# A change to a kernel

A Trainium2 kernel in raw Bass. Each change is traced through the code before it is run; then its result is given, and at the end why.

## The inputs

From the reference program:

~~~python
D_MODEL = 1024
BATCH = 1
SEQ = 512
DEPTH = 1
MIX_WIDTH = D_MODEL
MLSTM_WIDTH = MIX_WIDTH // 2
ATTN_WIDTH = MIX_WIDTH - MLSTM_WIDTH
MLSTM_HEADS = 4
MLSTM_HEAD_DIM = MLSTM_WIDTH // MLSTM_HEADS
MLSTM_QKV_BLOCK = 4
MLSTM_CONV = 5
MLSTM_CHUNK = 64
ATTN_HEAD_DIM = 64
ATTN_HEADS = ATTN_WIDTH // ATTN_HEAD_DIM
DILATED_PATTERNS = ((128, 1), (512, 4), (2048, 16))
ATTN_BLOCK = 64
REL_BUCKETS = 32
REL_MAX_DIST = 1024
N_EXPERTS = 16
EC_CAPACITY_FACTOR = 2
D_FF_EXPERT = 2 * D_MODEL
NORM_EPS = 1e-6
N_MOD = 6
PROJ_WIDTHS = (MLSTM_WIDTH, MLSTM_WIDTH, MLSTM_HEADS, MLSTM_HEADS, MLSTM_HEADS, MLSTM_HEADS,
               ATTN_WIDTH, ATTN_WIDTH, ATTN_WIDTH)
PROJ_TOTAL = sum(PROJ_WIDTHS)
DEPTH_2 = 2
N_META = 16
CHUNK = 128
PAD = (-N_META) % CHUNK
RET_HEADS = 4
RET_DK = 48
RET_DV = 96
RET_QK = RET_HEADS * RET_DK
RET_W = RET_HEADS * RET_DV
POOL_WINDOWS = (2, 4, 8, 16)
POOL_GROUP = 64
POOL_W = len(POOL_WINDOWS) * POOL_GROUP
FOX_HEADS = 6
FOX_DH = 64
def setup_inputs(seed=0):
    out = dict(first_inputs(seed))
    for name, value in second_inputs(seed + 1).items():
        if name != "x":
            out[name + "_2"] = value
    return out
def setup_inputs(seed=0):
    import zlib
    import numpy as np
    out = dict(_drawn_inputs(seed))
    spreads = {}
    factors = {'b_ada': 2.781,
     'norm1_g': 7.167,
     'conv_b': 5.921,
     'b_igate': 8.0,
     'mlstm_norm_g': 8.0,
     'mlstm_skip': 8.0,
     'q_norm_g': 8.0,
     'k_norm_g': 8.0,
     'rel_bias': 4.047,
     'norm2_g': 7.776,
     'b_router': 8.0,
     'ln_emb_g_2': 5.21,
     'ln_emb_b_2': 5.007,
     'ret_gn_g_2': 8.0,
     'ln1_g_2': 3.84,
     'ln1_b_2': 3.758,
     'ln2_g_2': 4.111,
     'ln2_b_2': 3.891}
    for name, (base, spread) in spreads.items():
        noise = np.random.default_rng([zlib.crc32(name.encode()), seed]).standard_normal(out[name].shape)
        drawn = base * np.exp(spread * noise) if base else spread * noise
        out[name] = jnp.asarray(drawn.astype(out[name].dtype))
    for name, factor in factors.items():
        out[name] = (out[name] * factor).astype(out[name].dtype)
    return out
~~~

## The kernel

This version passes the check below. Parts that the changes do not touch are left out, as marked.

~~~python
import math
from contextlib import ExitStack
import numpy as np
import concourse.bass as bass
from concourse import mybir
F32 = mybir.dt.float32
FR = mybir.dt.float32r
ALU = mybir.AluOpType
ACT = mybir.ActivationFunctionType
AX_X = mybir.AxisListType.X
P = 128
S = 512
D = 1024
KC = D // P
TT = S // P
SLOT = 4096
NSLOT = 6
MH, MD = 4, 128
AH, AD = 8, 64
TAPS = 5
NE, CAP, DFE = 16, 64, 2048
EPS1 = 1e-6
ROW_ADA, ROW_N1, ROW_C, ROW_N2, ROW_CW, ROW_CB, ROW_MG, ROW_SK, ROW_QG, ROW_KG = 0, 48, 56, 64, 72, 92, 96, 100, 104, 105
FIRST = 64
ROWS_A = 106
GROUP = 37
ROWS_B = 16 + 2 * GROUP
DIFFS = 2 * S - 1
ARENA = 24800
META = 16
L2 = S + META
LAYERS = 2
RH, RK, RV = 4, 48, 96
FH, FD = 6, 64
# ... lines 35 to 56 left out
    def count(self, stage, i=None):
        return self.start + (self.first[stage] + (self.size[stage] if i is None else i + 1))
# ... lines 59 to 63 left out
    def take(self, eng, banks, filled, stage, i):
        n = self.first[stage] + i
        eng.wait_ge(filled, self.start + (n + 1))
        return banks[(n + (self.start if self.base else 0)) % len(banks)]
def program(nc, a, out):
    with ExitStack() as ctx:
        def sb(name, shape):
            return ctx.enter_context(nc.sbuf_tensor(name, shape, F32))
        def sem(name):
            return ctx.enter_context(nc.semaphore(name))
        vpsum = ctx.enter_context(nc.psum_tensor("vpsum", [P, 4, 512], F32))
        apsum = ctx.enter_context(nc.psum_tensor("apsum", [P, 4, 512], F32))
        vbank = [vpsum[:, i, :] for i in range(4)]
        abank = [apsum[:, i, :] for i in range(4)]
        with ExitStack() as names:
            ring = names.enter_context(nc.sbuf_tensor("ring", [P, NSLOT, SLOT], F32))
            arena = names.enter_context(nc.sbuf_tensor("arena", [P, ARENA], F32))
        with ExitStack() as names:
            ring_r = names.enter_context(nc.sbuf_tensor("ring_r", [P, NSLOT, SLOT], F32))
            first_r = names.enter_context(nc.sbuf_tensor("first_r", [P, KC * S], F32))
# ... lines 84 to 92 left out
        def region(start, n, pattern, **kw):
            return arena[:, start:start + n].rearrange(pattern, **kw)
        R0 = 0
        xtok = region(R0, TT * D, "p (t d) -> p t d", t=TT)
        hT = region(R0, KC * S, "p (c t) -> p c t", c=KC)
        yT = region(R0, KC * S, "p (c t) -> p c t", c=KC)
        R1 = R0 + 4096
        xm = region(R1, MH * (S + 4), "p (c t) -> p c t", c=MH)
        htok = region(R1, TT * S, "p (t c) -> p t c", t=TT)
        R2 = R1 + MH * (S + 4)
        sigo = region(R2, MH * S, "p (c t) -> p c t", c=MH)
        R3 = R2 + MH * S
        xT = region(R3, KC * S, "p (c t) -> p c t", c=KC)
        sq = region(R3 + 4096, KC * S, "p (c t) -> p c t", c=KC)
# ... lines 107 to 132 stand in the diff
            return W[:, d, start:start + width]
        shared = sb("shared", [P, 2176])
        def share(start, n, pattern=None, rows=P, **kw):
            part = shared[0:rows, start:start + n]
            return part.rearrange(pattern, **kw) if pattern else part
        head_ones, flip = share(0, P), share(128, P)
        rowsA, rowsB = share(256, P, rows=ROWS_A), share(384, P, rows=ROWS_B)
# ... lines 140 to 151 left out
        ident = sb("ident", [P, P])
        ones = sb("ones", [P, P])
        colsA = sb("colsA", [P, ROWS_A])
# ... lines 155 to 161 left out
        wraw = sb("wraw", [P, 3, MH, 4])
        bmask = sb("bmask", [P, 32])
        qg8 = sb("qg8", [P, 1])
        ast = sb("ast", [P, 4, 4])
        hst = sb("hst", [P, 3, 16])
        den = sb("den", [P, 2, 2])
        bvec_d = nc.dram_tensor("bvec_d", (AH, DIFFS), F32, kind="Internal").ap()
        x_d = nc.dram_tensor("x_d", (P, KC * S), F32, kind="Internal").ap()
        btab = arena[0:33, R3 + 6144 + 1024:R3 + 6144 + 1024 + DIFFS]
        bvec = arena[0:AH, R3 + 6144 + 0:R3 + 6144 + DIFFS]
        bval = sb("bval", [33, AH])
        def mod_stages(lo, hi):
            return [st for i in range(lo, hi) for st in [(f"modrow{i}", 1), (f"modcol{i}", 1)]]
        def first_mods():
            return [(name, 1) for name in ("modrow0", "modrow1", "modcol0", "modrow2", "modcol1", "modrow3", "modcol2", "modcol3")]
# ... lines 177 to 199 stand in the diff
        loaded = [sem(f"loaded{i}") for i in range(NSLOT)]
        mod_used = sem("mod_used")
        vecA_in, vecB_in, x_in, gate_in, wraw_in, bias_in = sem("vecA_in"), sem("vecB_in"), sem("x_in"), sem("gate_in"), sem("wraw_in"), sem("bias_in")
        pool_const, dve_const = sem("pool_const"), sem("dve_const")
        dve_step, act_step = sem("dve_step"), sem("act_step")
# ... lines 205 to 213 stand in the diff
        h_high, h_low1, in_high, in_low = sem("h_high"), sem("h_low1"), sem("in_high"), sem("in_low")
        h_used, qk_scaled, h_normed, wgate_in, wgate_done, h2_scaled = sem("h_used"), sem("qk_scaled"), sem("h_normed"), sem("wgate_in"), sem("wgate_done"), sem("h2_scaled")
        wgate_rows = arena[:, 24336:24336 + KC * 16].rearrange("p (c n) -> p c n", c=KC)
        y_high, y_low, out_high, out_low = sem("y_high"), sem("y_low"), sem("out_high"), sem("out_low")
# ... lines 218 to 222 left out
        def row_used(i):
            return v_filled, V.count(f"modrow{i}")
        q_used, k_used, v_used = (v_filled, V.count("aqT")), (v_filled, V.count("akT")), (a_filled, A.count(f"av{TT - 1}"))
        xm_used, o_used = (v_filled, V.count("xm")), (a_filled, A.count("sigo"))
# ... lines 227 to 229 left out
        SLOT_OF = {name: place % NSLOT for name, place, _ in LOADS}
# ... lines 231 to 243 left out
        f_hi, f_lo = chunks(ring_r[:, 3, :]), chunks(first_r[:, :])
        y_hi = chunks(ring_r[:, 0, :])
# ... lines 246 to 301 left out
        EXPERT = D * DFE
# ... lines 303 to 369 left out
        FOX = [(pr, i) for pr in range(FP) for i in (TT, 0, 1, 2, 3)]
# ... lines 371 to 410 left out
        def unit_part(l, n, high, of=wring_r):
            words = unit_rows(n) * sum(cols for _, _, cols, _ in UNITS[n])
            return of[:, unit_slot(l, n), HALF2 * high:HALF2 * high + words]
        def unit_view(l, n, high, of=wring_r):
# ... lines 415 to 441 left out
        def _(sp):
# ... lines 443 to 467 left out
            def layer_unit(l, n):
                slot, at = unit_slot(l, n), 0
# ... lines 470 to 478 left out
                rows = unit_rows(n)
# ... lines 480 to 494 left out
        def _(pool):
# ... lines 496 to 503 left out
            pool.affine_select(out=bmask[:], in_=bmask[:], compare_op=ALU.is_ge, fill=0.0,
                               base=0, pattern=[[-4, 32]], channel_multiplier=1).then_inc(pool_const, 1)
            pool.wait_ge(pool_const, 6)
            pool.affine_select(out=bmask[:], in_=bmask[:], compare_op=ALU.is_ge, fill=0.0,
                               base=3, pattern=[[4, 32]], channel_multiplier=-1).then_inc(pool_const, 1)
            for i, nm in enumerate(("w_q_blk", "w_k_blk", "w_v_blk")):
                pool.dma_start(wraw[:, i, :, :], a[nm][0].rearrange("(h g) i j -> (g i) h j", h=MH)).then_inc(wraw_in, 16)
# ... lines 511 to 514 left out
                    for d in range(2):
                        pool.tensor_copy(wgate[:, :, k, 32 * q + 4 * d:32 * q + 4 * d + 4], wgate_rows[:, :, 8 * d + 4 * k:8 * d + 4 * k + 4]).then_inc(wgate_done, 1)
            def input_low(i):
# ... lines 518 to 537 stand in the diff
                if h % 4 < 2:
                    pool.wait_ge(loaded[at], 16 * NTH[f"out{i}"])
                    pool.wait_ge(*OUT_HIGH_FREE[i])
                    pool.tensor_copy(high.bitcast(FR), src).then_inc(out_high, 1)
# ... lines 542 to 548 stand in the diff
                    if jt < TT - 1:
                        pool.wait_ge(factor_done, 2 * ((TT - 1) * (u // TT) + jt) + d + 1)
                    else:
                        pool.wait_ge(a_freed, A.count(f"rows{u // TT}", d))
                    diagonal = E[:, u % 2, d, jt * P:jt * P + P]
# ... lines 554 to 581 left out
            def link(ins):
                steps[0] += 1
                ins.then_inc(pool_step, 1)
                pool.wait_ge(pool_step, steps[0])
            for l in range(LAYERS):
                for g in range(4):
                    r = 64 * (g % 2)
                    offset = l * (4 * 64 * 64) + g * 64 * 64
# ... lines 590 to 605 left out
                low, high, full = slice(0, 64), slice(64, 128), slice(0, 128)
# ... lines 607 to 624 left out
        def _(act):
# ... lines 626 to 635 left out
            def take(stage, i=0):
                return A.take(act, abank, a_filled, stage, i)
# ... lines 638 to 645 left out
            def input_high(i):
                at = SLOT_OF[f"in{i}"]
# ... lines 648 to 694 left out
            for t in range(TT):
                act.activation(av[:, t, :], take(f"av{t}")[:, :], ACT.Copy).then_inc(a_freed, 1)
# ... lines 697 to 702 left out
            for c in range(MH):
                act.activation(sigo[:, c, :], take("sigo", c)[:, :], ACT.Sigmoid).then_inc(a_freed, 1)
            act.wait_ge(m_done, 2)
# ... lines 706 to 728 stand in the diff
                               scale=1.0 if c < MH else 1.0 / math.sqrt(MD)).then_inc(a_freed, 1)
            act.wait_ge(gneg_done, 1)
            steps = 2
            for h in range(MH):
                for jt in range(TT):
                    u = h * TT + jt
                    for d in range(2):
                        b = take(f"rows{h}", d)
                        if u >= 2 and d == 0:
                            act.wait_ge(weight_done, u - 1)
                        elif u >= 2:
                            act.wait_ge(v_freed, V.count(f"score{(u - 2) // TT}", (u - 2) % TT))
                        lo, hi = (jt * P, S) if d == 0 else (0, jt * P + P)
                        r = 36 * d + h
                        diag = slice(jt * P, jt * P + P)
                        act.activation(E[:, u % 2, d, diag], b[:, diag], ACT.Relu, scale=-1.0,
                                       bias=gneg[:, jt, r:r + 1]).then_inc(act_step, 1)
# ... lines 746 to 753 left out
            for h in range(MH):
                for t in range(TT):
# ... lines 756 to 759 left out
                    act.activation(rms1[:, n % 4 * P:n % 4 * P + P], htok[:, t, h * P:h * P + P], ACT.Square,
                                   accum_out=hst[:, 0, 4 * h + t:4 * h + t + 1]).then_inc(hsq_done, 1)
# ... lines 762 to 777 left out
            def token_rows(i):
                b = take("h2tok", i)
                rows = h2tok[:, i // 2, :].rearrange("p (c q) -> p q c", c=KC)[:, 64 * (i % 2):64 * (i % 2) + 64, :]
# ... lines 781 to 844 left out
            for l in range(LAYERS):
                VLl, ALl = VL.layer(l), AL.layer(l)
                def take(stage, i=0):
                    return ALl.take(act, apair, a_filled, stage, i)
# ... lines 849 to 918 left out
                def heads_out(pr):
                    act.wait_ge(fo_filled, FP * l + pr + 1)
                    act.activation(mix_hi[:, 5 + pr, 0:S].bitcast(FR), abank[3][:, :], ACT.Copy).then_inc(m_high, 1)
                    act.wait_ge(turnM_filled, (FU + 1) * (FP * l + pr + 1))
                    act.activation(mix_hi[:, 5 + pr, S:L2].bitcast(FR), abank[2][:, 2 * P:2 * P + META], ACT.Copy).then_inc(m_high, 1)
                for u, (pr, i) in enumerate(FOX):
# ... lines 925 to 929 left out
                    for e in range(2):
                        act.wait_ge(v_freed, VLl.count(f"fs{u}", e))
                        x = flog[0:n, u % 2, e, 0:w]
                        act.activation(x, x, ACT.Exp, bias=ast[0:n, 2 * (u % 2) + e, 0:1], scale=-1.0,
                                       accum_out=ast[0:n, 2 * (u % 2) + e, 2:3]).then_inc(fprob_done, 1)
# ... lines 935 to 970 left out
        def _(dve):
            steps = [0]
            def link(ins):
                steps[0] += 1
                ins.then_inc(dve_step, 1)
                dve.wait_ge(dve_step, steps[0])
            def take(stage, i=0):
                return V.take(dve, vbank, v_filled, stage, i)
# ... lines 979 to 987 left out
            dve.memset(xm[:, :, 0:2], 0.0).then_inc(dve_const, 1)
            dve.memset(xm[:, :, S + 2:S + 4], 0.0).then_inc(dve_const, 1)
            for c in range(KC):
                dve.tensor_copy(xT[:, c, :], take("xT", c)[:, :]).then_inc(v_freed, 1)
            dve.tensor_copy(colsA[:, 0:FIRST], take("colsA")[:, 0:FIRST]).then_inc(v_freed, 1)
            dve.wait_ge(silu_c, 1)
            dve.tensor_copy(cs32[:], cs[:].rearrange("p (c o) -> p c o", o=1).broadcast_to([P, KC, 32])).then_inc(cs_ready, 1)
# ... lines 995 to 1001 stand in the diff
                dve.tensor_tensor(mod[:, f], take(f"modcol{i}")[:, 0:4], colsA[:, f], ALU.add).then_inc(v_freed, 1)
            def modulation(lo, hi):
                for i in range(lo, hi):
                    mod_row(i)
                    mod_col(i)
            dve.wait_ge(a_freed, A.count("ms1"))
            link(dve.reciprocal(rms1[:], rms1[:]))
# ... lines 1009 to 1022 left out
            def stream_low(c):
                dve.wait_ge(h_high, c + 1)
                dve.wait_ge(h_used, c + 1)
                dve.tensor_tensor(f_lo[:, c, :].bitcast(FR), hT[:, c, :], f_hi[:, c, :], ALU.subtract).then_inc(h_low1, 1)
            for c in range(KC):
                dve.tensor_scalar(hT[:, c, :], hT[:, c, :], g1s[:, c:c + 1], mod[:, c:c + 1], ALU.mult, ALU.add).then_inc(h_done, 1)
                if c >= 1:
                    stream_low(c - 1)
            dve.wait_ge(gate_in, 16 * 4)
            for k in range(2):
                dve.tensor_scalar(gates[0:40, k, :], take("gates", k)[0:40, :], bgate[:, k:k + 1], None, ALU.add).then_inc(v_freed, 1)
# ... lines 1034 to 1047 stand in the diff
            dve.memset(gates[0:40, 4, :], 0.0)
            dve.memset(negM[:], 0.0)
            link(dve.memset(gates[0:40, 2, :], 1.0))
            for q, way in ((0, 1), (32, -1)):
                rows = slice(q, q + 8)
                Bc = gates[rows, 4, ::way]
                link(dve.tensor_tensor_scan(Bc, gates[rows, 2, ::way], gates[rows, 1, ::way], 0.0, ALU.mult, ALU.add))
            for q, way in ((0, 1), (32, -1)):
                rows = slice(q, q + 8)
                link(dve.tensor_tensor(gates[rows, 3, :], gates[rows, 0, :], gates[rows, 4, :], ALU.subtract))
# ... lines 1058 to 1064 stand in the diff
                x_ = (aq if c < 4 else ak)[:, c % 4, :]
                g_ = qg8[:, 0:1] if c < 4 else colsA[:, ROW_KG:ROW_KG + 1]
                dve.scalar_tensor_tensor(x_, x_, g_, asq[:, c % 4, :], ALU.mult, ALU.mult).then_inc(qk_scaled, 1)
                if c >= 4:
# ... lines 1069 to 1133 stand in the diff
                for jt in range(TT):
                    u = h * TT + jt
                    b = take(f"score{h}", jt)
                    for d in range(2):
                        dve.wait_ge(factor_cut, 2 * u + d + 1)
                        lo, hi = (jt * P, S) if d == 0 else (0, jt * P + P)
                        dve.tensor_tensor(Wt(d, jt), b[:, lo:hi], E[:, u % 2, d, lo:hi], ALU.mult)\
                           .then_inc(weight_done if d == 0 else v_freed, 1)
                for t in range(TT):
# ... lines 1143 to 1150 left out
                    link(dve.reciprocal(den[:, 1, :], den[:, 0, :]))
                    dve.tensor_scalar(hn, vpsum[:, k, 0:MD], den[:, 1, 0:1], None, ALU.mult).then_inc(v_freed, 1)
                    dve.wait_ge(v_freed, V.count(f"hout{h}", 2 * t))
                    dve.scalar_tensor_tensor(hn, vpsum[:, k + 1, 0:MD], den[:, 1, 1:2], hn, ALU.mult, ALU.add).then_inc(v_freed, 1)
                    dve.wait_ge(v_freed, V.count(f"hout{h}", 2 * t + 1))
            dve.wait_ge(hrms_done, 1)
            link(dve.reciprocal(hst[:, 2, :], hst[:, 1, :]))
            for h in range(MH):
                for t in range(TT):
# ... lines 1160 to 1171 stand in the diff
                if h >= 1:
                    output_low(h - 1)
            output_low(MH - 1)
            dve.wait_ge(xre_in, 16)
            for c in range(KC):
                dve.scalar_tensor_tensor(x2[:, c, :], take("mix", c)[:, :], mod[:, 16 + c:17 + c], xre[:, c, :],
                                         ALU.mult, ALU.add).then_inc(v_freed, 1)
            link(dve.scalar_tensor_tensor(g2s[:], mod[:, 32:40], 1.0, colsA[:, ROW_N2:ROW_N2 + 8], ALU.add, ALU.mult))
            dve.wait_ge(a_freed, A.count("ms2"))
# ... lines 1181 to 1293 left out
                def take(stage, i=0):
                    return VLl.take(dve, vpair, v_filled, stage, i)
# ... lines 1296 to 1363 left out
                def heads_out(pr):
                    dve.wait_ge(m_high, MIXES * l + 5 + 2 * pr + 1)
                    dve.tensor_tensor(mix_lo[:, 5 + pr, 0:S].bitcast(FR), abank[3][:, :], mix_hi[:, 5 + pr, 0:S], ALU.subtract).then_inc(fo_freed, 1)
                    dve.wait_ge(m_high, MIXES * l + 5 + 2 * pr + 2)
                    dve.tensor_tensor(mix_lo[:, 5 + pr, S:L2].bitcast(FR), abank[2][:, 2 * P:2 * P + META], mix_hi[:, 5 + pr, S:L2], ALU.subtract).then_inc(turnM_freed, 1)
# ... lines 1369 to 1431 left out
        def _(pe):
            def vclaim(stage, i=0):
                return V.claim(pe, vbank, v_freed, stage, i)
            def aclaim(stage, i=0):
                return A.claim(pe, abank, a_freed, stage, i)
# ... lines 1437 to 1448 left out
            def mod_row(i):
                w = weights(f"ada{i}")
                b = vclaim(f"modrow{i}")
                for c in range(KC):
                    q = 32 * (c % 4)
                    last = pe.matmul(b[q:q + 32, :], cs32[:, c, :], w[:, c, :], start=c < 4, stop=c >= 4)
                last.then_inc(v_filled, 1)
            def mod_col(i):
                b = vclaim(f"modcol{i}")
                pe.wait_ge(v_freed, V.count(f"modrow{i}"))
                for j in range(4):
                    last = pe.matmul(b[:, j:j + 1], mod_buffer(i)[:, j * P:j * P + P], inv32[:], start=True, stop=True)
                last.then_inc(v_filled, 1)
# ... lines 1462 to 1520 left out
            for i in range(3):
                lo, hi = 400 * i, min(400 * i + 400, DIFFS)
# ... lines 1523 to 1536 left out
            for m in range(MH):
                mod_row(4 + m)
                dense(aclaim("sigo", m), w, stream, m, a_filled)
                mod_col(4 + m)
            pe.wait_ge(m_done, 2)
            pe.wait_ge(expm_done, 1)
            for i in range(2):
                b = vclaim("gcol", i)
# ... lines 1545 to 1598 stand in the diff
                    r = 36 * d + h
                    pe.matmul(b[:, :], ident[0:40, r:r + 1].broadcast_to([40, P]), negM[:], start=True, stop=True).then_inc(a_filled, 1)
                for jt in range(TT):
                    b = vclaim(f"score{h}", jt)
                    if jt == 0:
                        pe.wait_ge(a_freed, A.count("qkm"))
                    pe.matmul(b[:, :], km[:, h, jt * P:jt * P + P], qm[:, h, :], start=True, stop=True).then_inc(v_filled, 1)
                for t in range(TT):
                    for d in range(2):
# ... lines 1608 to 1613 left out
                        for jt in tiles:
                            at = (t - jt if d == 0 else t) * P
# ... lines 1616 to 1781 left out
                def vclaim(stage, i=0):
                    return VLl.claim(pe, vpair, v_freed, stage, i)
                def aclaim(stage, i=0):
                    return ALl.claim(pe, apair, a_freed, stage, i)
# ... lines 1786 to 2019 left out
    count = sum(((n % dil == 0) & (n // dil <= win // (2 * dil))).astype(np.int64) for win, dil in ((128, 1), (512, 4), (2048, 16)))
# ... lines 2021 to 2060 left out
~~~

## The check

Each version is built for the chip and then run in the instruction-level simulator with its race detector on. The run must end, and the outputs must be finite and agree with the reference within bounds. A version can fail by a data race, a semaphore race, a deadlock, NaN or inf, wrong values, a read of memory that it has not written, or a refusal by the build. The simulator fills memory that was never written with NaN and refuses most reads of bytes that still belong to an earlier tile.

## Change 1, to the kernel above

~~~diff
--- before.py
+++ after.py
@@ -107,26 +107,23 @@
         aq = region(R3, 4 * S, "p (c t) -> p c t", c=4)
         ak = region(R3 + 2048, 4 * S, "p (c t) -> p c t", c=4)
         av = region(R3 + 4096, 4 * S, "p (t c) -> p t c", t=TT)
-        atok = region(R3 + 6144, TT * S, "p (t c) -> p t c", t=TT)
         R4 = R3 + 8192
-        toep = region(R4, 2 * 896, "p (a x) -> p a x", a=2)
+        bias = region(R3 + 6144, 2 * 2 * 896, "p (a e x) -> p a e x", a=2, e=2)
+        weight = region(R3 + 9744, 2 * 2 * S, "p (a e x) -> p a e x", a=2, e=2)
+        weightT = region(R3 + 11792, 2 * 2 * S, "p (a e x) -> p a e x", a=2, e=2)
         asq = region(R4, 4 * S, "p (c t) -> p c t", c=4)
-        qz = region(R4 + 1792, 2 * S, "p (a x) -> p a x", a=2)
-        logit = region(R4 + 2816, 2 * S, "p (a x) -> p a x", a=2)
-        prob = region(R4 + 3840, 2 * S, "p (a x) -> p a x", a=2)
-        probT = region(R4 + 4864, 2 * S, "p (a x) -> p a x", a=2)
         gates = region(R4 + 2816, 5 * S, "p (k t) -> p k t", k=5)
         R5 = R4 + 5888
-        hankel = region(R5, 1024, "p (a x) -> p a x", a=1)
         modr = region(R5, 1024, "p (a x) -> p a x", a=2)
-        xc = region(R3, MH * S, "p (c t) -> p c t", c=MH)
+        xc = [region(at, S, "p t -> p t") for at in (R3 + 13840, R3 + 14352, R0 + 1024, R0 + 1536)]
+        tap = region(R0, S, "p t -> p t")
         qm = region(R3 + 2048, MH * S, "p (c t) -> p c t", c=MH)
         km = region(R3 + 4096, MH * S, "p (c t) -> p c t", c=MH)
         vm = region(R3 + 6144, TT * MH * 129, "p (t h d) -> p t h d", t=TT, h=MH)
-        wbd = region(R3 + 8208, 3 * MH * P, "p (i h d) -> p i h d", i=3, h=MH)
+        wbd = [region(at, MH * P, "p (h d) -> p h d", h=MH) for at in (R3 + 8208, R3 + 8720, R0 + 512)]
         W = region(R3 + 9744, 2 * 1280, "p (d x) -> p d x", d=2)
-        E = region(R3 + 12304, 2 * 2 * S, "p (a d t) -> p a d t", a=2, d=2)
-        assert R3 + 14352 <= R5 + 1024 <= ARENA
+        E = region(R3, 2 * 2 * S, "p (a d t) -> p a d t", a=2, d=2)
+        assert R3 + 14864 <= R5 + 1024 <= ARENA
         def Wt(d, jt):
             start, width = (sum(S - P * j for j in range(jt)), S - P * jt) if d == 0 else \
                            (sum(P * (j + 1) for j in range(jt)), P * (jt + 1))
@@ -177,23 +174,21 @@
         def attention_stages():
             for u in range(AU + 2):
                 if u < AU:
-                    if u % TT == 0:
-                        yield f"toep{u // TT}", 2
-                    yield f"logits{u}", 1
-                if u >= 2:
-                    yield f"aout{u - 2}", 1
+                    yield f"logits{u}", 2
                 if u in MOD_ROW_AT:
                     yield f"modrow{MOD_ROW_AT[u]}", 1
                 if u - 1 in MOD_ROW_AT:
                     yield f"modcol{MOD_ROW_AT[u - 1]}", 1
-        AU = AH * TT
-        MOD_ROW_AT = {1 + 4 * k: 8 + k for k in range(4)}
+        PAIRS = AH // 2
+        AU = PAIRS * TT
+        MOD_ROW_AT = {0: 11, 3: 8, 4: 9, 6: 10}
+        MOD_PREV = {11: 7, 8: 11, 9: 8, 10: 9}
         V = Plan([("xT", KC), ("colsA", 1)] + first_mods() + [("gates", 2), ("aqT", 4), ("akT", 4), ("colsA2", 1), ("colsB", 1), ("bvec", 3),
                   ("xm", MH)] + mod_stages(4, 8) + [("gcol", 2)] + list(attention_stages())
                  + [("vm", TT)] + [st for h in range(MH) for st in [(f"score{h}", TT), (f"hout{h}", 2 * TT)]]
                  + [("ymT", MH), ("mix", KC), ("route", TT), ("affE", 1), ("rankE", 1)])
         A = Plan([("ms1p", 1), ("ms1", 1)] + [st for t in range(TT) for st in [(f"av{t}", 1), (f"ss{t}", 1)]] + [(f"ss{c}", 1) for c in range(4, 8)]
-                 + [("sigo", MH), ("probT", AU), ("yaT", 4), ("qkm", 2 * MH)] + [(f"rows{h}", 2) for h in range(MH)]
+                 + [("sigo", MH), ("qkm", 2 * MH)] + [(f"rows{h}", 2) for h in range(MH)]
                  + [("ms2p", 1), ("ms2", 1), ("h2tok", 2 * TT)])
         v_filled, v_freed = sem("v_filled"), sem("v_freed")
         a_filled, a_freed = sem("a_filled"), sem("a_freed")
@@ -205,9 +200,12 @@
         silu_c, cs_ready, sq_done, h_done, x_stored = sem("silu_c"), sem("cs_ready"), sem("sq_done"), sem("h_done"), sem("x_stored")
         conv_done, xc_done, wbd_done = sem("conv_done"), sem("xc_done"), sem("wbd_done")
         logf_part, m_done, expm_done = sem("logf_part"), sem("m_done"), sem("expm_done")
-        asq_done, qk_normed, gneg_done = sem("asq_done"), sem("qk_normed"), sem("gneg_done")
-        bvec_out, hankel_in, hankel_used = sem("bvec_out"), sem("hankel_in"), sem("hankel_used")
-        qz_done, logits_done, prob_done = sem("qz_done"), sem("logits_done"), sem("prob_done")
+        asq_done, gneg_done = sem("asq_done"), sem("gneg_done")
+        bvec_out, bias_tiles = sem("bvec_out"), (sem("bias_tiles0"), sem("bias_tiles1"))
+        exp_done, prob_done = sem("exp_done"), sem("prob_done")
+        turn_full, turn_read = (sem("turn_full0"), sem("turn_full1")), (sem("turn_read0"), sem("turn_read1"))
+        pair_out, ya_high, ya_low = sem("pair_out"), sem("ya_high"), sem("ya_low")
+        tap_step, late_conv, wbd_v = sem("tap_step"), sem("late_conv"), sem("wbd_v")
         factor_done, factor_cut, weight_done = sem("factor_done"), sem("factor_cut"), sem("weight_done")
         hsq_done, hrms_done, hnorm_done, ym_done = sem("hsq_done"), sem("hrms_done"), sem("hnorm_done"), sem("ym_done")
         out_sem = sem("out_sem")
@@ -518,20 +516,37 @@
                 pool.wait_ge(in_high, i + 1)
                 k = SLOT_OF[f"in{i}"]
                 pool.tensor_tensor(ring_r[:, k, :].bitcast(FR), ring[:, k, :], ring_r[:, HIGH_SLOT[i], :], ALU.subtract).then_inc(in_low, 1)
-            def load_hankel(h):
-                pool.dma_start(hankel[:, 0, 0:896], bass.AP(bvec_d.tensor, bvec_d.offset + h * DIFFS, [[1, P], [1, 896]])).then_inc(hankel_in, 16)
+            def load_bias(pr):
+                pool.dma_start(bias[:, pr % 2, :, :], bass.AP(bvec_d.tensor, bvec_d.offset + 2 * pr * DIFFS, [[1, P], [DIFFS, 2], [1, 896]])).then_inc(bias_tiles[pr % 2], 16)
             for i in (Q_W, K_W, V_W):
                 input_low(i)
             pool.wait_ge(v_freed, V.count("bvec"))
             pool.dma_start(bvec_d, bvec).then_inc(bvec_out, 16)
             pool.wait_ge(bvec_out, 16)
-            load_hankel(0)
+            load_bias(0)
             input_low(XM_W)
             input_low(O_W)
-            for h in range(AH):
-                if h >= 1:
-                    pool.wait_ge(v_filled, V.count(f"toep{h - 1}"))
-                    load_hankel(h)
+            pool.wait_ge(qk_scaled, 8)
+            load_bias(1)
+            pool.wait_ge(*o_used)
+            pool.wait_ge(v_freed, V.count("xm"))
+            taps = [0]
+            def linked(ins):
+                taps[0] += 1
+                ins.then_inc(tap_step, 1)
+                pool.wait_ge(tap_step, taps[0])
+            for c in (2, 3):
+                linked(pool.tensor_scalar(xc[c], xm[:, c, 0:S], colsA[:, ROW_CW + c:ROW_CW + c + 1],
+                                          colsA[:, ROW_CB + c:ROW_CB + c + 1], ALU.mult, ALU.add))
+                for w in range(1, TAPS):
+                    r = ROW_CW + 4 * w + c
+                    linked(pool.tensor_scalar(tap, xm[:, c, w:w + S], colsA[:, r:r + 1], None, ALU.mult))
+                    added = pool.tensor_tensor(xc[c], xc[c], tap, ALU.add)
+                    if w < TAPS - 1:
+                        linked(added)
+                added.then_inc(late_conv, 1)
+                pool.wait_ge(late_conv, c - 1)
+            def output_part(h):
                 i, k = h // 4, h % 2
                 at, words = SLOT_OF[f"out{i}"], slice(2048 * k, 2048 * k + 2048)
                 src, high, low = ring[:, at, words], ring_r[:, OUT_HIGH_SLOT[i], words], ring_r[:, at, words]
@@ -542,7 +557,16 @@
                 else:
                     pool.wait_ge(out_high, 2 * i + 2)
                     pool.tensor_tensor(low.bitcast(FR), src, high, ALU.subtract).then_inc(out_low, 1)
-                pool.wait_ge(hankel_in, 16 * (h + 1))
+            pool.wait_ge(v_freed, V.count(f"logits{TT - 1}"))
+            load_bias(2)
+            for h in range(4):
+                output_part(h)
+            pool.wait_ge(v_freed, V.count(f"logits{2 * TT - 1}"))
+            load_bias(3)
+            for h in range(4, 8):
+                output_part(h)
+            for k in range(2):
+                pool.wait_ge(bias_tiles[k], 16 * PAIRS // 2)
             for u in range(MH * TT):
                 jt = u % TT
                 for d, way in ((0, 1), (1, -1)):
@@ -706,23 +730,23 @@
             act.activation(gates[0:40, 4, :], gates[0:40, 4, :], ACT.Exp, scale=-1.0).then_inc(expm_done, 1)
             for u in range(AU + 1):
                 if u < AU:
-                    act.wait_ge(logits_done, u + 1)
-                    if u >= 2:
-                        act.wait_ge(a_filled, A.count("probT", u - 2))
-                    act.activation(prob[:, u % 2, :], logit[:, u % 2, :], ACT.Exp, bias=ast[:, u % 4, 1:2],
-                                   accum_out=ast[:, u % 4, 2:3]).then_inc(prob_done, 1)
+                    for e in range(2):
+                        act.wait_ge(v_freed, V.count(f"logits{u}", e))
+                        x, at = weight[:, u % 2, e, :], 2 * (u % 2) + e
+                        act.activation(x, x, ACT.Exp, bias=ast[:, at, 0:1], scale=-1.0, accum_out=ast[:, at, 2:3]).then_inc(exp_done, 1)
                 if u >= 1:
                     v = u - 1
-                    b = take("probT", v)
                     if v >= 2:
-                        act.wait_ge(v_filled, V.count(f"aout{v - 2}"))
-                    act.activation(probT[:, v % 2, :], b[:, :], ACT.Copy).then_inc(a_freed, 1)
-            for c in range(4):
-                b = take("yaT", c)
-                act.activation(y_hi[:, 4 + c, :].bitcast(FR), b[:, :], ACT.Copy).then_inc(y_high, 1)
+                        act.wait_ge(pair_out, v - 1)
+                    for e in range(2):
+                        act.wait_ge(turn_full[e], v + 1)
+                        act.activation(weightT[:, v % 2, e, :], abank[e][:, :], ACT.Copy).then_inc(turn_read[e], 1)
             for c in range(MH):
-                act.wait_ge(conv_done, c + 1)
-                act.activation(xc[:, c, :], xc[:, c, :], ACT.Silu).then_inc(xc_done, 1)
+                if c < 2:
+                    act.wait_ge(conv_done, c + 1)
+                else:
+                    act.wait_ge(late_conv, c - 1)
+                act.activation(xc[c], xc[c], ACT.Silu).then_inc(xc_done, 1)
             for c in range(2 * MH):
                 b = take("qkm", c)
                 act.activation((qm if c < MH else km)[:, c % MH, :], b[:, :], ACT.Copy,
@@ -995,7 +1019,7 @@
             def mod_row(i):
                 b = take(f"modrow{i}")
                 if i >= 2:
-                    dve.wait_ge(v_filled, V.count(f"modcol{i - 2 if i < 4 else i - 1}"))
+                    dve.wait_ge(v_filled, V.count(f"modcol{i - 2 if i < 4 else MOD_PREV.get(i, i - 1)}"))
                 dve.tensor_copy(mod_buffer(i), b[:, :]).then_inc(v_freed, 1)
             def mod_col(i):
                 f = slice(4 * i, 4 * i + 4)
@@ -1034,14 +1058,14 @@
             stream_low(KC - 1)
             dve.wait_ge(x_stored, 16)
             for c in range(4):
-                dve.tensor_copy(aq[:, c, :], take("aqT", c)[:, :]).then_inc(v_freed, 1)
+                dve.tensor_copy(aq[:, c, ::-1], take("aqT", c)[:, :]).then_inc(v_freed, 1)
             for c in range(4):
                 dve.tensor_copy(ak[:, c, :], take("akT", c)[:, :]).then_inc(v_freed, 1)
             dve.tensor_copy(colsA[:, FIRST:ROWS_A], take("colsA2")[:, FIRST:ROWS_A]).then_inc(v_freed, 1)
             dve.tensor_copy(colsB[:], take("colsB")[:, 0:ROWS_B]).then_inc(v_freed, 1)
             for i in range(3):
                 lo, hi = 400 * i, min(400 * i + 400, DIFFS)
-                dve.tensor_copy(bvec[:, lo:hi], take("bvec", i)[0:AH, 0:hi - lo]).then_inc(v_freed, 1)
+                dve.tensor_scalar(bvec[:, lo:hi], take("bvec", i)[0:AH, 0:hi - lo], -1.0, None, ALU.mult).then_inc(v_freed, 1)
             dve.wait_ge(logf_part, 1)
             link(dve.scalar_tensor_tensor(gates[0:40, 1, :], gates[0:40, 1, :], 0.0, gates[0:40, 2, :], ALU.min, ALU.subtract))
             dve.memset(gates[0:40, 3, :], 0.0)
@@ -1058,7 +1082,7 @@
                 link(dve.tensor_tensor_scan(negM[rows, ::way], gates[rows, 3, ::way], gates[rows, 3, ::way], 0.0, ALU.max, ALU.max))
                 link(dve.tensor_tensor(gates[rows, 4, :], gates[rows, 4, :], negM[rows, :], ALU.add))
                 dve.tensor_scalar(negM[rows, :], negM[rows, :], -1.0, None, ALU.mult).then_inc(m_done, 1)
-            link(dve.tensor_scalar(qg8[:], colsA[:, ROW_QG:ROW_QG + 1], 1.0 / math.sqrt(AD), None, ALU.mult))
+            link(dve.tensor_scalar(qg8[:], colsA[:, ROW_QG:ROW_QG + 1], -1.0 / math.sqrt(AD), None, ALU.mult))
             for c in range(8):
                 dve.wait_ge(a_freed, A.count(f"ss{c}"))
                 link(dve.reciprocal(asq[:, c % 4, :], asq[:, c % 4, :]))
@@ -1069,65 +1093,75 @@
                     dve.tensor_copy(xm[:, c - 4, 2:S + 2], take("xm", c - 4)[:, :]).then_inc(v_freed, 1)
                 if c == 7:
                     dve.wait_ge(qk_scaled, 8)
-            modulation(4, 8)
+            def early_conv(c):
+                link(dve.tensor_scalar(xc[c], xm[:, c, 0:S], colsA[:, ROW_CW + c:ROW_CW + c + 1],
+                                       colsA[:, ROW_CB + c:ROW_CB + c + 1], ALU.mult, ALU.add))
+                for w in range(1, TAPS):
+                    r = ROW_CW + 4 * w + c
+                    added = dve.scalar_tensor_tensor(xc[c], xm[:, c, w:w + S], colsA[:, r:r + 1], xc[c], ALU.mult, ALU.add)
+                    if w < TAPS - 1:
+                        link(added)
+                added.then_inc(conv_done, 1)
+            dve.wait_ge(v_freed, V.count("xm"))
+            for i in range(4, 8):
+                mod_row(i)
+                if i < 6:
+                    early_conv(i - 4)
+                mod_col(i)
             for i in range(2):
                 dve.tensor_copy(gcol[:, TT * i:TT * i + TT, :], take("gcol", i)[:, 0:160].rearrange("p (k r) -> p k r", r=40)).then_inc(v_freed, 1)
             dve.wait_ge(v_freed, V.count("gcol"))
             dve.tensor_scalar(gneg[:], gcol[:, 0:TT, :], -1.0, None, ALU.mult).then_inc(gneg_done, 1)
-            dve.memset(qz, 0.0).then_inc(qk_normed, 1)
-            dve.wait_ge(qk_normed, 1)
-            dve.wait_ge(bvec_out, 16)
-            for u in range(AU + 2):
+            dve.wait_ge(wraw_in, 48)
+            dve.wait_ge(pool_const, 7)
+            def block_diagonal(i, done):
+                for h in range(MH):
+                    dve.tensor_tensor(wbd[i][:, h, :].rearrange("p (g j) -> p g j", j=4),
+                                      wraw[:, i, h:h + 1, :].broadcast_to([P, 32, 4]),
+                                      bmask[:].rearrange("p (g o) -> p g o", o=1).broadcast_to([P, 32, 4]),
+                                      ALU.mult).then_inc(done, 1)
+            def normalised(u):
+                dve.wait_ge(exp_done, 2 * u + 2)
+                at = 2 * (u % 2)
+                link(dve.reciprocal(ast[:, at:at + 2, 3], ast[:, at:at + 2, 2]))
+                for e in range(2):
+                    x = weight[:, u % 2, e, :]
+                    dve.tensor_scalar(x, x, ast[:, at + e, 3:4], None, ALU.mult).then_inc(prob_done, 1)
+            def heads_out(pr):
+                dve.wait_ge(pair_out, TT * (pr + 1))
+                if pr == 0:
+                    dve.wait_ge(*row_used(10))
+                high = y_hi[:, 4 + pr, ::-1]
+                dve.tensor_copy(high.bitcast(FR), abank[2 + pr % 2][:, :]).then_inc(ya_high, 1)
+                dve.wait_ge(ya_high, pr + 1)
+                dve.tensor_tensor(f_lo[:, 4 + pr, ::-1].bitcast(FR), abank[2 + pr % 2][:, :], high, ALU.subtract).then_inc(ya_low, 1)
+            for u in range(AU + 1):
                 if u < AU:
-                    h, qt = divmod(u, TT)
+                    pr, qt = divmod(u, TT)
                     if qt == 0:
-                        if h >= 2:
-                            dve.wait_ge(v_filled, V.count(f"logits{u - TT - 1}"))
-                        rows = slice(AD * (h % 2), AD * (h % 2) + AD)
-                        dve.tensor_copy(qz[rows, h % 2, :], aq[rows, h // 2, :]).then_inc(qz_done, 1)
-                        for i in range(2):
-                            dve.tensor_copy(toep[:, h % 2, 448 * i:448 * i + 448], take(f"toep{h}", i)[:, 0:448]).then_inc(v_freed, 1)
-                        dve.wait_ge(v_freed, V.count(f"toep{h}"))
-                    b = take(f"logits{u}")
-                    if u >= 2:
-                        dve.wait_ge(prob_done, u - 1)
-                    off = 384 - P * qt
-                    dve.tensor_tensor_reduce(out=logit[:, u % 2, :], in0=b[:, :], in1=toep[:, h % 2, off:off + S], scale=1.0,
-                                             scalar=-3e38, op0=ALU.add, op1=ALU.max,
-                                             accum_out=ast[:, u % 4, 0:1]).then_inc(v_freed, 1)
-                    dve.wait_ge(v_freed, V.count(f"logits{u}"))
-                    dve.tensor_scalar(ast[:, u % 4, 1:2], ast[:, u % 4, 0:1], -1.0, None, ALU.mult).then_inc(logits_done, 1)
-                if u >= 2:
-                    v = u - 2
-                    h, qt = divmod(v, TT)
-                    link(dve.reciprocal(ast[:, v % 4, 3:4], ast[:, v % 4, 2:3]))
-                    b = take(f"aout{v}")
-                    dve.tensor_scalar(atok[:, qt, AD * h:AD * h + AD], b[:, 0:AD], ast[:, v % 4, 3:4], None, ALU.mult).then_inc(v_freed, 1)
+                        dve.wait_ge(bias_tiles[pr % 2], 16 * (pr // 2 + 1))
+                    for e in range(2):
+                        if u >= 2:
+                            dve.wait_ge(turn_full[e], u - 1)
+                        dve.tensor_tensor_reduce(out=weight[:, u % 2, e, :], in0=take(f"logits{u}", e)[:, :], in1=bias[:, pr % 2, e, P * qt:P * qt + S],
+                                                 scale=1.0, scalar=3e38, op0=ALU.add, op1=ALU.min,
+                                                 accum_out=ast[:, 2 * (u % 2) + e, 0:1]).then_inc(v_freed, 1)
+                if u >= 1:
+                    normalised(u - 1)
                 if u in MOD_ROW_AT:
                     mod_row(MOD_ROW_AT[u])
                 if u - 1 in MOD_ROW_AT:
                     mod_col(MOD_ROW_AT[u - 1])
-            for c in range(4):
-                dve.wait_ge(y_high, c + 1)
-                dve.tensor_tensor(f_lo[:, 4 + c, :].bitcast(FR), A.take(dve, abank, a_filled, "yaT", c)[:, :], y_hi[:, 4 + c, :], ALU.subtract).then_inc(a_freed, 1)
-            for c in range(MH):
-                link(dve.tensor_scalar(xc[:, c, :], xm[:, c, 0:S], colsA[:, ROW_CW + c:ROW_CW + c + 1],
-                                       colsA[:, ROW_CB + c:ROW_CB + c + 1], ALU.mult, ALU.add))
-                for w in range(1, TAPS):
-                    r = ROW_CW + 4 * w + c
-                    tap = dve.scalar_tensor_tensor(xc[:, c, :], xm[:, c, w:w + S], colsA[:, r:r + 1], xc[:, c, :], ALU.mult, ALU.add)
-                    if w < TAPS - 1:
-                        link(tap)
-                tap.then_inc(conv_done, 1)
-            dve.wait_ge(wraw_in, 48)
-            dve.wait_ge(pool_const, 7)
-            for i in range(3):
-                for h in range(MH):
-                    dve.tensor_tensor(wbd[:, i, h, :].rearrange("p (g j) -> p g j", j=4),
-                                      wraw[:, i, h:h + 1, :].broadcast_to([P, 32, 4]),
-                                      bmask[:].rearrange("p (g o) -> p g o", o=1).broadcast_to([P, 32, 4]),
-                                      ALU.mult).then_inc(wbd_done, 1)
+                if u % TT == 3 and u >= 7:
+                    heads_out(u // TT - 1)
+                if u == 9:
+                    dve.wait_ge(*o_used)
+                    block_diagonal(2, wbd_v)
+            dve.wait_ge(v_freed, V.count(f"logits{AU - 1}"))
+            for i in range(2):
+                block_diagonal(i, wbd_done)
             dve.memset(vm[:, :, :, MD:MD + 1], 1.0).then_inc(wbd_done, 1)
+            heads_out(PAIRS - 1)
             for t in range(TT):
                 dve.tensor_copy(vm[:, t, :, 0:MD], take("vm", t)[:, :].rearrange("p (h d) -> p h d", h=MH)).then_inc(v_freed, 1)
             for h in range(MH):
@@ -1160,12 +1194,12 @@
                     hn = htok[:, t, h * P:h * P + P]
                     dve.tensor_scalar(hn, hn, hst[:, 2, 4 * h + t:4 * h + t + 1], None, ALU.mult).then_inc(hnorm_done, 1)
             def output_low(h):
-                dve.wait_ge(y_high, 4 + h + 1)
+                dve.wait_ge(y_high, h + 1)
                 dve.tensor_tensor(f_lo[:, h, :].bitcast(FR), yT[:, h, :], y_hi[:, h, :], ALU.subtract).then_inc(y_low, 1)
             for h in range(MH):
-                link(dve.tensor_scalar(xc[:, h, :], xc[:, h, :], colsA[:, ROW_SK + h:ROW_SK + h + 1], None, ALU.mult))
+                link(dve.tensor_scalar(xc[h], xc[h], colsA[:, ROW_SK + h:ROW_SK + h + 1], None, ALU.mult))
                 b = take("ymT", h)
-                dve.scalar_tensor_tensor(yT[:, h, :], b[:, :], colsA[:, ROW_MG + h:ROW_MG + h + 1], xc[:, h, :],
+                dve.scalar_tensor_tensor(yT[:, h, :], b[:, :], colsA[:, ROW_MG + h:ROW_MG + h + 1], xc[h],
                                          ALU.mult, ALU.add).then_inc(v_freed, 1)
                 dve.wait_ge(v_freed, V.count("ymT", h))
                 dve.tensor_tensor(yT[:, h, :], yT[:, h, :], sigo[:, h, :], ALU.mult).then_inc(ym_done, 1)
@@ -1545,54 +1579,56 @@
                 for k in range(TT):
                     last = pe.transpose(b[:, 40 * k:40 * k + 40], gates[0:40, 3 + i, k * P:k * P + P], ident[0:40, 0:40])
                 last.then_inc(v_filled, 1)
-            pe.wait_ge(qk_normed, 1)
+            pe.wait_ge(qk_scaled, 8)
+            pe.wait_ge(a_freed, A.count("sigo"))
+            def attention_logits(u):
+                pr, qt = divmod(u, TT)
+                for e in range(2):
+                    rows = slice(AD * e, AD * e + AD)
+                    pe.matmul(vclaim(f"logits{u}", e)[:, :], aq[rows, pr, P * qt:P * qt + P], ak[rows, pr, :], start=True, stop=True).then_inc(v_filled, 1)
+            def attention_turns(u):
+                for e in range(2):
+                    pe.wait_ge(prob_done, 2 * u + e + 1)
+                    if u >= 1:
+                        pe.wait_ge(turn_read[e], u)
+                    for kt in range(TT):
+                        last = pe.transpose(abank[e][:, kt * P:kt * P + P], weight[:, u % 2, e, kt * P:kt * P + P], ident[:])
+                    last.then_inc(turn_full[e], 1)
+            def attention_values(u):
+                pr, qt = divmod(u, TT)
+                if qt == 0 and pr >= 2:
+                    pe.wait_ge(ya_low, pr - 1)
+                for kt in range(TT):
+                    for e in range(2):
+                        pe.wait_ge(turn_read[e], u + 1)
+                        hv = slice(AD * (2 * pr + e), AD * (2 * pr + e) + AD)
+                        last = pe.matmul(abank[2 + pr % 2][AD * e:AD * e + AD, P * qt:P * qt + P], av[:, kt, hv], weightT[:, u % 2, e, kt * P:kt * P + P],
+                                         start=kt == 0, stop=kt == TT - 1)
+                last.then_inc(pair_out, 1)
             for u in range(AU + 2):
                 if u < AU:
-                    h, qt = divmod(u, TT)
-                    if qt == 0:
-                        pe.wait_ge(hankel_in, 16 * (h + 1))
-                        for i in range(2):
-                            pe.matmul(vclaim(f"toep{h}", i)[:, 0:448], flip[:], hankel[:, 0, 448 * i:448 * i + 448],
-                                      start=True, stop=True).then_inc(v_filled, 1)
-                        pe.wait_ge(qz_done, h + 1)
-                    b = vclaim(f"logits{u}")
-                    pe.matmul(b[:, :], qz[:, h % 2, qt * P:qt * P + P], ak[:, h // 2, :], start=True, stop=True).then_inc(v_filled, 1)
+                    attention_logits(u)
                 if 1 <= u <= AU:
-                    v = u - 1
-                    b = aclaim("probT", v)
-                    pe.wait_ge(prob_done, v + 1)
-                    for kt in range(TT):
-                        last = pe.transpose(b[:, kt * P:kt * P + P], prob[:, v % 2, kt * P:kt * P + P], ident[:])
-                    last.then_inc(a_filled, 1)
+                    attention_turns(u - 1)
                 if u >= 2:
-                    v = u - 2
-                    h = v // TT
-                    b = vclaim(f"aout{v}")
-                    pe.wait_ge(a_freed, A.count("probT", v))
-                    for kt in range(TT):
-                        last = pe.matmul(b[:, 0:AD], probT[:, v % 2, kt * P:kt * P + P], av[:, kt, AD * h:AD * h + AD],
-                                         start=kt == 0, stop=kt == TT - 1)
-                    last.then_inc(v_filled, 1)
+                    attention_values(u - 2)
                 if u in MOD_ROW_AT:
                     mod_row(MOD_ROW_AT[u])
                 if u - 1 in MOD_ROW_AT:
                     mod_col(MOD_ROW_AT[u - 1])
-            pe.wait_ge(v_freed, V.count(f"aout{AU - 1}"))
-            for c in range(4):
-                b = aclaim("yaT", c)
-                for t in range(TT):
-                    last = pe.transpose(b[:, t * P:t * P + P], atok[:, t, c * P:c * P + P], ident[:])
-                last.then_inc(a_filled, 1)
-            pe.wait_ge(wbd_done, 3 * MH + 1)
-            pe.wait_ge(a_freed, A.count("yaT"))
-            for m in range(2 * MH):
-                pe.wait_ge(xc_done, m % MH + 1)
-                pe.matmul(aclaim("qkm", m)[:, :], wbd[:, m // MH, m % MH, :], xc[:, m % MH, :], start=True, stop=True).then_inc(a_filled, 1)
+            pe.wait_ge(wbd_v, MH)
             for t in range(TT):
                 b = vclaim("vm", t)
                 for h in range(MH):
-                    last = pe.matmul(b[:, h * P:h * P + P], xm[:, h, 2 + t * P:2 + t * P + P], wbd[:, 2, h, :], start=True, stop=True)
+                    last = pe.matmul(b[:, h * P:h * P + P], xm[:, h, 2 + t * P:2 + t * P + P], wbd[2][:, h, :], start=True, stop=True)
                 last.then_inc(v_filled, 1)
+            pe.wait_ge(wbd_done, 2 * MH + 1)
+            pe.wait_ge(ya_low, PAIRS)
+            for e in range(2):
+                pe.wait_ge(turn_read[e], AU)
+            for m in range(2 * MH):
+                pe.wait_ge(xc_done, m % MH + 1)
+                pe.matmul(aclaim("qkm", m)[:, :], wbd[m // MH][:, m % MH, :], xc[m % MH], start=True, stop=True).then_inc(a_filled, 1)
             for h in range(MH):
                 for d in range(2):
                     b = aclaim(f"rows{h}", d)
~~~

### Trace

1. Diff, in order.
- Arena: `atok`, `toep`, `qz`, `logit`, `prob`, `probT` and `hankel` go. `bias`, `weight`, `weightT`, `tap` and lists `xc`, `wbd` come; `E` moves to R3.
- Plans: `logits{u}` has 2 entries per pair step, AU=16, rows in order 11, 8, 9, 10; A loses `probT` and `yaT`.
- Semaphores: `bias_tiles`, `exp_done`, `turn_full`, `turn_read`, `pair_out`, `ya_high`, `ya_low`, `tap_step`, `late_conv`, `wbd_v`.
- Pool: `load_bias`, convolution for c=2,3, `output_part`.
- ACT: Exp in place, turn copies, SiLU waits.
- DVE: reversed `aq`, negated `bvec` and `qg8`, early convolution, min-reduce, `heads_out`, block diagonals, `output_low` count.
- PE: logits, turns, values, `vm` before `qkm`.

2. Addresses. R3=8208, R4=R3+8192, R5=R3+14080. `bias` is R3+6144..9728, `weight` 9744..11792, `weightT` 11792..13840, `xc[0..1]` 13840..14864. The assert gives 23072 <= 23312 <= 24800. `xc[0..1]` overlaps `modr` (14080..15104). Does a mod row still live there? The old `hankel` held R5..+1024 while rows 4 to 11 ran, so those rows are elsewhere. Rows 0-3 end at `modcol3`, which DVE takes before `early_conv`.

3. R0 aliases. `ring_r` and `first_r` are allocated after `ring` and `arena` are released, so `first_r` lies on R0..4096. `tap` (0..512), `wbd[2]` (512..1024) and `xc[2..3]` (1024..2048) take old chunks 0-3; `f_lo[:, 4 + pr]` takes 2048..4096. Pool has `pool.wait_ge(*o_used)`, DVE has `dve.wait_ge(*o_used)` at u==9, and PE passes `A.count("sigo")` before logits. Stream reads are finished in each case. Later `yT[2]` shares bytes with `xc[2]`: output and in1 have the same addresses, while `yT[1]` covers only `wbd[2]`, already consumed by `vm`. The two groups are disjoint at each live moment.

4. Bias contents. Offset `2 * pr * DIFFS` with `[[1, P], [DIFFS, 2], [1, 896]]` gives bias[p,e,x]=bvec[2pr+e, p+x], maximum index 127+895=1022. Formerly the entry was bvec[511-q+k]. With `aq[:, c, ::-1]`, row p of tile qt is q=511-128qt-p, so bvec[128qt+p+k] is needed; the slice starts at `P * qt`, and 384+512=896 fits. Both terms are negated; the minimum m feeds Exp(-x+m), the usual softmax. `y_hi[:, 4 + pr, ::-1]` and the matching `f_lo` restore token order.

5. Bias DMAs. Load 0 covers `bvec` and `btab` after `bvec_out` 16 and v_freed `bvec`. Load 1 covers 7936..9728, meeting `asq` (8192..10240), after `qk_scaled` 8. Load 2 follows both reads of logits3; load 3 follows logits7. DVE waits 16, 16, 32, 32 on alternating semaphores. Each semaphore has one load in flight: load 2 is issued only after DVE passed 16 on semaphore 0. Pool's last wait, 16*4//2=32, matches.

6. `weight` and `weightT` cover `gates` (11008..13568). DVE has `v_freed, V.count("gcol")` before u=0, hence both transposes are complete; ACT writes `weightT` only after `turn_full`. `W` covers both later, after PE has gone on to scores. `E` covers `aq`, `qm` covers `ak`, `km` covers `av`: each follows a PE result issued after the last read, and matmuls complete in program order, as the Trainium skill's TensorE page states.

7. Loop by hand. u=0: DVE reduces two logits (v_freed), handles modrow11. u=1: reduces, `normalised(0)` waits exp_done 2, prob_done reaches 2; PE turns(0) waits 1 then 2, turn_full reaches 1. u=2: DVE waits `turn_full[e]` 1 before overwriting `weight[0]`. ACT at v=2 waits pair_out 1 before `weightT[0]`. PE turns(1) waits turn_read 1. Middle, u=8: values(8) waits ya_low 1 before bank 2; DVE gave it at u=7 after pair_out 4, which PE issued in iteration 5. Last: turns(15) wait prob_done 31 and 32, values(15) takes pair_out to 16, `heads_out(3)` reads bank 3. No cycle. `ast` slot reuse is covered by exp_done and the linked reciprocal.

8. Mod rows. Does adjacent 8, 9 lock? Around u=4 the plan is modrow8, logits4 x2, modrow9, modcol8. DVE's row 9 waits v_filled modcol8; PE's modcol8 needs modrow8 freed, which is also its bank's earlier owner. Row 9's copy does not gate it. MOD_PREV gives 7, 11, 8, 9, the order of the one buffer. Whether `ada11` is loaded without needing rows 8-10 used lies in the omitted LOADS lines; nothing printed shows a cycle.

9. PSUM. Turns use banks 0 and 1, values 2 and 3. Is interleaving e=0 and e=1 groups in one bank safe when both use start at kt==0? Outputs are partitions 0-63 and 64-127, different quadrants; the Trainium skill's PSUM page confines the clear to the bank times the quadrants written. Different qt use different columns after the previous group closed. The two logits row tiles of one step write separate V banks. Then `qkm` starts at A index 18, bank 2, after ya_low 4 and turn_read 16.

10. Convolution. Pool reads `colsA` and `xm` after v_freed `xm`, cumulative over `colsA2`. Every tap and add is linked, the last by late_conv 1 then 2; ACT waits c-1, the same 1 and 2. The edge memsets are signalled on `dve_const`, whose waiters are omitted; they lie far earlier on DVE's strict FIFO.

11. Block diagonals 0 and 1 (R3+8208..9232) and `vm` (from R3+6144) overwrite `bias` after v_freed of logits15. PE waits wbd_v 4 and wbd_done 2*4+1=9; DVE issues exactly those. `y_high` now comes only from the mLSTM part, so `output_low` waits h+1. PE's final waits are omitted; `y_low` still counts 4, and attention chunks are covered by ya_low 4.

12. y_hi slot 0 is written at u=7, formerly after the loop. `row_used(10)` guards it, and row 10 ran at u=6. f_lo's reading of `high` waits ya_high pr+1. Operands are legal: DVE has one PSUM input, Pool none, matmul operand pairs start at the same partition 0 or 64.

13. Plan totals drop by 36 in A and 48 in V, both multiples of 4, so the bank phase is kept. Net 8 more semaphores; the total is not printed.

14. No fault is found. The riskiest new access is the early write of `y_hi` and `f_lo` chunks 4-7; `dve.wait_ge(*row_used(10))`, with PE's wait for `sigo`, closes it. What remains is the omitted load order for row 11 and the longer life of `xc[0..1]` at R3+13840 against omitted regions. The forecast is a pass.

Verdict before the run: it passes the check (chance of passing: 77 in 100).

### Result

The version passed the check. It also gave the right result on a Trainium2 chip.

## Why change 1 passed

A near version failed with a semaphore race:

~~~text
SemaphoreRace: DVE (I-2857) waits for semaphore $135 bias_tiles >= 16, which can be met by Pool (I-535) (incremented it to 16) and also by Pool (I-541) (incremented it to 32): on hardware the wait may pass after either.
~~~

From that version to this one:

~~~diff
--- before.py
+++ after.py
@@ -202,5 +202,5 @@
         logf_part, m_done, expm_done = sem("logf_part"), sem("m_done"), sem("expm_done")
         asq_done, gneg_done = sem("asq_done"), sem("gneg_done")
-        bvec_out, bias_tiles = sem("bvec_out"), sem("bias_tiles")
+        bvec_out, bias_tiles = sem("bvec_out"), (sem("bias_tiles0"), sem("bias_tiles1"))
         exp_done, prob_done = sem("exp_done"), sem("prob_done")
         turn_full, turn_read = (sem("turn_full0"), sem("turn_full1")), (sem("turn_read0"), sem("turn_read1"))
@@ -518,5 +518,5 @@
                 pool.tensor_tensor(ring_r[:, k, :].bitcast(FR), ring[:, k, :], ring_r[:, HIGH_SLOT[i], :], ALU.subtract).then_inc(in_low, 1)
             def load_bias(pr):
-                pool.dma_start(bias[:, pr % 2, :, :], bass.AP(bvec_d.tensor, bvec_d.offset + 2 * pr * DIFFS, [[1, P], [DIFFS, 2], [1, 896]])).then_inc(bias_tiles, 16)
+                pool.dma_start(bias[:, pr % 2, :, :], bass.AP(bvec_d.tensor, bvec_d.offset + 2 * pr * DIFFS, [[1, P], [DIFFS, 2], [1, 896]])).then_inc(bias_tiles[pr % 2], 16)
             for i in (Q_W, K_W, V_W):
                 input_low(i)
@@ -566,5 +566,6 @@
             for h in range(4, 8):
                 output_part(h)
-            pool.wait_ge(bias_tiles, 16 * PAIRS)
+            for k in range(2):
+                pool.wait_ge(bias_tiles[k], 16 * PAIRS // 2)
             for u in range(MH * TT):
                 jt = u % TT
@@ -1139,5 +1140,5 @@
                     pr, qt = divmod(u, TT)
                     if qt == 0:
-                        dve.wait_ge(bias_tiles, 16 * (pr + 1))
+                        dve.wait_ge(bias_tiles[pr % 2], 16 * (pr // 2 + 1))
                     for e in range(2):
                         if u >= 2:
~~~

The easiest place to break is the prefetch of the bias tiles. Pool issues `load_bias(0)` and then `load_bias(1)` behind `pool.wait_ge(qk_scaled, 8)`, and nothing makes it wait for load 0 to land. Both can be in flight when DVE reaches its wait for pair 0.

With a single `bias_tiles`, that wait for 16 can be met by either load. The message says so: Pool I-535 brings it to 16 and I-541 to 32, so they are loads 0 and 1, the first two to add 16 each. The Trainium skill's DMA page gives the chip side: engines finish independently, so increments of a second DMA can fill the count before the first has landed. DVE could then read an unfinished `bias[:, 0]`. The near version's chip behaviour was not run.

Here `bias_tiles[pr % 2]` gives each buffer its own semaphore, and DVE waits for `16 * (pr // 2 + 1)`: 16, 16, 32, 32. Loads 2 and 3 follow `v_freed` of `logits3` and `logits7`. DVE signals those only after passing 16 on the same semaphore, so each semaphore has one load in flight. Pool's closing wait is 32 on each.

The rule comes from the message and that skill page.

The trace in hindsight. Step 5 decided it: "Each semaphore has one load in flight", with the waits 16, 16, 32, 32 recounted correctly. Step 14 named the early `y_hi` and `f_lo` writes as riskiest, while the near version failed at the bias semaphore.

Step 5, "Load 0 covers `bvec` and `btab`": load 0 spans R3+6144 to 7936, but `btab` spans R3+7168 to 8191. Its tail falls under load 1, which Pool issues later and which is covered by the same `bvec` wait. Step 6, "`W` covers both later": `W` ends at R3+12304, so it covers all of `weight` but only the first 512 words of `weightT`. Step 7, "Middle, u=8": 8 is the argument of `attention_values`, which PE calls in iteration 10. Neither slip changes the ordering argument.

Steps 2 (`mod_buffer`), 8 (`LOADS`), 10 (`dve_const` waiters), 11 (PE's final waits), 12 (which loads use ring slot 0) and 13 (semaphore total) leaned on left-out lines. The pass and the chip run settle the open doubts over the load order for row 11 and the life of `xc[0..1]` for the runs made.

To carry over. When a change prefetches DMA tiles into alternating buffers, check whether a second load on one semaphore is ordered neither after the wait for the first nor after the first's increments; if so, order it after one of them or give each buffer its own semaphore, with each reload's increment ordered after the previous wait on it or after the increments which that wait counted.
